# A change to a kernel

A Trainium2 kernel in Tile for eight cores. Each change is traced through the code before it is run; then its result is given, and at the end why.

## The inputs

From the reference program:

~~~python
D_MODEL = 1024
BATCH = 1
SEQ = 1024
DEPTH = 1
DEC_BATCH = 1
DEC_SEQ = 2048
PAST_LEN = 128
MIX_WIDTH = 2 * D_MODEL
W_A = MIX_WIDTH // 2
W_B = MIX_WIDTH - W_A
CHUNK = 128
A_HEADS = 4
A_HEAD_DIM = W_A // A_HEADS
B_GROUP_CH = 16
B_GROUPS = W_B // B_GROUP_CH
B_STATE = 64
N_DIR = 2
PROJ_COLS = 3 * W_A + 2 * W_B
EPS = 1e-6
DT_MIN = 1e-3
DT_MAX = 1e-1
kernel_name = "hymba_gmlp_s5_bidir_encoder"
_drawn_inputs = setup_float32
def setup_float32(seed: int = 0) -> dict:
    key = jax.random.key(0)
    ks = jax.random.split(key, 24)
    f32 = jnp.float32
    x_prompt = jax.random.normal(ks[0], (BATCH, SEQ, D_MODEL), f32)
    x_sample = jax.random.normal(ks[1], (DEC_BATCH, DEC_SEQ, D_MODEL), f32)
    norm_g = 1.0 + 0.05 * jax.random.normal(ks[2], (DEPTH, D_MODEL), f32)
    w_in = jax.random.normal(ks[3], (DEPTH, D_MODEL, PROJ_COLS), f32) * D_MODEL ** -0.5
    ln_g = 1.0 + 0.05 * jax.random.normal(ks[4], (DEPTH, W_A), f32)
    ln_b = 0.02 * jax.random.normal(ks[5], (DEPTH, W_A), f32)
    w_s = jax.random.normal(ks[6], (DEPTH, A_HEADS, CHUNK, CHUNK), f32) * CHUNK ** -0.5
    b_s = 1.0 + 0.1 * jax.random.normal(ks[7], (DEPTH, A_HEADS, CHUNK), f32)
    shp = (DEPTH, N_DIR, B_GROUPS, B_STATE)
    lam_re = -0.5 + 0.01 * jax.random.normal(ks[8], shp, f32)
    lam_im = math.pi * jnp.arange(B_STATE, dtype=f32) + 0.01 * jax.random.normal(ks[9], shp, f32)
    log_dt = jax.random.uniform(ks[10], (DEPTH, N_DIR, B_GROUPS), f32,
                                math.log(DT_MIN), math.log(DT_MAX))
    bshp = (DEPTH, N_DIR, B_GROUPS, B_STATE, B_GROUP_CH)
    b_re = jax.random.normal(ks[11], bshp, f32) * (2 * B_GROUP_CH) ** -0.5
    b_im = jax.random.normal(ks[12], bshp, f32) * (2 * B_GROUP_CH) ** -0.5
    cshp = (DEPTH, N_DIR, B_GROUPS, B_GROUP_CH, B_STATE)
    c_re = jax.random.normal(ks[13], cshp, f32) * (2 * B_STATE) ** -0.5
    c_im = jax.random.normal(ks[14], cshp, f32) * (2 * B_STATE) ** -0.5
    d_skip = jax.random.normal(ks[15], (DEPTH, W_B), f32)
    w_glu = jax.random.normal(ks[16], (DEPTH, W_B, W_B), f32) * W_B ** -0.5
    b_glu = 0.02 * jax.random.normal(ks[17], (DEPTH, W_B), f32)
    w_out = jax.random.normal(ks[18], (DEPTH, MIX_WIDTH, D_MODEL), f32) * MIX_WIDTH ** -0.5
    final_g = 1.0 + 0.05 * jax.random.normal(ks[19], (D_MODEL,), f32)
    return {"x_prompt": x_prompt, "x_sample": x_sample, "norm_g": norm_g, "w_in": w_in,
            "ln_g": ln_g, "ln_b": ln_b, "w_s": w_s, "b_s": b_s,
            "lam_re": lam_re, "lam_im": lam_im, "log_dt": log_dt,
            "b_re": b_re, "b_im": b_im, "c_re": c_re, "c_im": c_im,
            "d_skip": d_skip, "w_glu": w_glu, "b_glu": b_glu, "w_out": w_out,
            "final_g": final_g}
def setup_float32(seed=0):
    import zlib
    import numpy as np
    out = dict(_drawn_inputs(seed))
    spreads = {}
    factors = {'ln_g': 4.592,
     'ln_b': 8.0,
     'lam_re': 64.0,
     'lam_im': 38.792,
     'log_dt': 39.864,
     'b_re': 55.056,
     'b_im': 55.0,
     'c_re': 55.032,
     'c_im': 55.112,
     'b_glu': 64.0,
     'b_s': 3.395,
     'w_glu': 2.717}
    for name, (base, spread) in spreads.items():
        noise = np.random.default_rng([zlib.crc32(name.encode()), seed]).standard_normal(out[name].shape)
        drawn = base * np.exp(spread * noise) if base else spread * noise
        out[name] = __import__('jax').numpy.asarray(drawn.astype(out[name].dtype))
    for name, factor in factors.items():
        out[name] = (out[name] * factor).astype(out[name].dtype)
    return out
def setup_inputs():
    return {k: jnp.asarray(v).astype(jnp.bfloat16) for k, v in setup_float32(0).items()}
~~~

## The kernel

This version passes the check below. Parts that the changes do not touch are left out, as marked.

~~~python
import math
from concourse import bass, mybir
from concourse.masks import make_identity
from concourse.kernels.custom_comms.mesh import tile_mesh_einops_device
from concourse.kernels.custom_comms.operand import DstId, remote_transfer
from concourse.libnrt import PhysicalAddress, get_dma_mask_from_physical, logical_to_physical_core_id
BF = mybir.dt.bfloat16
F32 = mybir.dt.float32
ACT = mybir.ActivationFunctionType
ALU = mybir.AluOpType
AX = mybir.AxisListType
GROUPS = [list(range(8))]
ALL = ("core_a", "core_b", "hbm")
EPS = 1e-6
MAGIC = 12582912.0
def input_shard_spec():
    return {
        "x_prompt": (None, ALL, None),
        "x_sample": (None, ALL, None),
        "lam_re": (None, None, ALL, None),
        "lam_im": (None, None, ALL, None),
        "log_dt": (None, None, ALL),
# ... lines 23 to 28 left out
def kernel(tc, ins, outs):
    ET = mybir.EngineType
    with tc.manual_schedule(engines={ET.PE, ET.Activation, ET.SP, ET.Pool, ET.DVE}):
        build(tc, ins, outs)
def build(tc, ins, outs):
    nc = tc.nc
    P = 128
    V, G, S = nc.vector, nc.gpsimd, nc.scalar
    from contextlib import ExitStack
    with ExitStack() as es:
        wp = es.enter_context(tc.sbuf_pool(name="w", bufs=1))
        sp = es.enter_context(tc.sbuf_pool(name="s", bufs=1))
        rot = es.enter_context(tc.sbuf_pool(name="rot", bufs=2))
        ps = es.enter_context(tc.psum_pool(name="ps", bufs=1))
        dr = es.enter_context(tc.tile_pool(name="dr", bufs=1, space=bass.MemoryType.DRAM))
        def st(shape, dt=BF, name=None):
            return sp.tile(shape, dt, name=name)
        def s8(name, w=8):
            return st([P, w], F32, name=name)
        def tt(o, a, b, op, e=V):
            e.tensor_tensor(o, a, b, op=op)
        def psum(tag, shape, dt=F32, bufs=1):
            return ps.tile(shape, dt, name=tag, tag=tag, bufs=bufs)
        w_in = ins["w_in"][0, :, :].rearrange("(k p) c -> p k c", p=P)
        def load_w(name, src, c0, tag, pieces=2, e=nc.sync):
            t = wp.tile([P, 8, 1024], BF, name=name, tag=tag)
            n = 1024 // pieces
            for i in range(pieces):
                e.dma_start(out=t[:, :, n * i : n * i + n], in_=src[:, :, c0 + n * i : c0 + n * i + n])
            return t
        x_sb = sp.tile([P, 3, 1024], BF, name="x_sb", tag="XS")
        S.dma_start(out=x_sb[:, 0, :], in_=ins["x_prompt"][0, :, :])
        w_x = wp.tile([P, 8, 1024], BF, name="w_x", tag="wA")
# ... lines 62 to 65 left out
        wsn = sp.tile([P, 4, P], BF, name="wsn", tag="WSN")
# ... lines 67 to 94 left out
        w_v = wp.tile([P, 8, 1024], BF, name="w_v", tag="wC")
# ... lines 96 to 107 left out
        def rstd_of(dst, src, scale, bias, tag):
            t = rot.tile([P, 1], F32, name="rs_" + tag)
            V.tensor_scalar(t[:], src, scale, bias, op0=ALU.mult, op1=ALU.add)
            G.tensor_tensor(dst, t[:], mhalf[:], op=ALU.pow)
        hT = sp.tile([P, 8, 384], BF, name="hT", tag="T3")
# ... lines 113 to 115 left out
        def sq_x(j):
            ss = rot.tile([P, 1], F32, name="ss")
            junk = rot.tile([P, 1024], BF, name="junk", tag="ob", bufs=1)
            S.activation(junk[:], x_sb[:, j, :], ACT.Square, accum_out=ss[:])
            return ss
        def rs_x(ss):
            rs = rot.tile([P, 1], F32, name="rs")
            rstd_of(rs[:], ss[:], 1.0 / 1024, EPS, "x")
            return rs
        def nrm_x(j, rs):
            xn = rot.tile([P, 1024], BF, name="xn", tag="xn")
            V.tensor_scalar(xn[:], x_sb[:, j, :], rs[:], None, op0=ALU.mult)
            return xn
        def tr_x(j, xn):
            tp = psum("tp", [P, 8, P], BF) if j == 2 else psum("y", [P, 8, P], BF, bufs=2)
            for k in range(8):
                nc.tensor.transpose(tp[:, k, :], xn[:, k * P : (k + 1) * P], ident[:])
            return tp
        def ev_x(j, tp):
            V.tensor_tensor(
                hT[:, :, j * P : (j + 1) * P], tp[:], ng.unsqueeze(2).to_broadcast([P, 8, P]), op=ALU.mult
            )
        xb = sp.tile([P, 3, 1024], BF, name="xb", tag="T1")
        def x_b(i, j):
            pt = psum("mm", [P, 512], bufs=3)
            for k in range(8):
                nc.tensor.matmul(
                    pt[:], hT[:, k, j * P : (j + 1) * P], w_x[:, k, 512 * i : 512 * i + 512],
                    start=k == 0, stop=k == 7,
                )
            S.copy(xb[:, j, 512 * i : 512 * i + 512], pt[:])
        warm = psum("u", [P, P], F32, bufs=2)
        def warm_up(n):
            for i in range(n):
                nc.tensor.matmul(warm[:], ident[:], ident[:], start=True, stop=True)
# ... lines 151 to 199 left out
        tt(angk[:, :, 0:16], kk[:], bc(fr_[:], 16), ALU.mult)
        V.tensor_copy(angk[:, :, 16:17], fr_[:].unsqueeze(2))
        x_b(0, 0)
        tp2 = tr_x(2, xn2)
# ... lines 204 to 206 left out
        ck = st([P, 8, 17], F32, name="ck")
        V.tensor_scalar(n1k[:], angk[:], MAGIC, None, op0=ALU.add)
        V.scalar_tensor_tensor(n1k[:], n1k[:], MAGIC, angk[:], op0=ALU.subtract, op1=ALU.subtract)
        phi = s8("phi")
        V.tensor_scalar(phi[:], fr_[:], 8.0, None, op0=ALU.mult)
        V.tensor_scalar(nf[:], phi[:], MAGIC, None, op0=ALU.add)
        V.scalar_tensor_tensor(phi[:], nf[:], MAGIC, phi[:], op0=ALU.subtract, op1=ALU.subtract)
        V.tensor_scalar(phi[:, 0:4], phi[:, 0:4], -1.0, None, op0=ALU.mult)
        den, t8 = s8("den"), s8("t8")
        tt(den[:], lre, lre, ALU.mult)
        tt(t8[:], lim, lim, ALU.mult)
        tt(den[:], den[:], t8[:], ALU.add)
        V.reciprocal(den[:], den[:])
        S.activation(sk[:], n1k[:], ACT.Sin, scale=-6.2831845)
# ... lines 221 to 223 left out
        tabc = sp.tile([P, 8, 256], BF, name="tabc", tag="TC")
        tabs = sp.tile([P, 8, 256], BF, name="tabs", tag="TS")
        angt = sp.tile([P, 6, 256], F32, name="angt", tag="uT")
        angu = sp.tile([P, 2, 256], F32, name="angu", tag="yT0")
        angs = {d: angt[:, n] if n < 6 else angu[:, n - 6] for n, d in enumerate((0, 4, 1, 5, 2, 6, 3, 7))}
        rnd = {}
        def table_ang(d):
            S.mul(angs[d], kidx[:], phi[:, d : d + 1])
            rnd[d] = rot.tile([P, 256], F32, name="rnd", tag=("a1", "a2")[d // 4])
            S.activation(rnd[d][:], kidx[:], ACT.Identity, scale=phi[:, d : d + 1], bias=magic[:])
        def table_arg(d):
            V.scalar_tensor_tensor(angs[d], rnd[d][:], MAGIC, angs[d], op0=ALU.subtract, op1=ALU.subtract)
        def table_sin(d):
            S.activation(tabs[:, d, :], angs[d], ACT.Sin, scale=-6.2831845)
            S.activation(angs[d], angs[d], ACT.Sin, scale=3.1415925)
            S.activation(angs[d], angs[d], ACT.Square)
            if d % 4:
                table_cos(d, G)
        def table_cos(d, e):
            e.tensor_scalar(tabc[:, d, :], angs[d], -2.0, 1.0, op0=ALU.mult, op1=ALU.add)
        x_b(0, 1)
        table_ang(0)
        x_b(0, 2)
        cps = psum("y", [P, 2, P], BF, bufs=2)
        for i in range(2):
            nc.tensor.transpose(cps[:, i, :], cnat[:, i, :], ident[:])
        x_b(1, 0)
        xall_p = dr.tile([1024, P], BF, name="xall_p")
        xall_s = dr.tile([2048, P], BF, name="xall_s")
        tile_mesh_einops_device(
            tc, xall_p[:], xb[:, 0, :], rearrange="R p (S c) -> S (R p) c", sizes={"S": 8},
            replica_groups=GROUPS, stream="xp",
        )
        table_ang(4)
        table_ang(1)
        xk = sp.tile([P, 3, 1024], BF, name="xk", tag="T2")
        tt(ck[:], ck[:], ck[:], ALU.mult)
        h2 = s8("h2")
        V.tensor_scalar(h2[:], ck[:, :, 16], 2.0, None, op0=ALU.mult)
        V.tensor_scalar(ck[:], ck[:], -2.0, 1.0, op0=ALU.mult, op1=ALU.add)
        pr = st([P, 8, 17], F32, name="pr")
        pi = st([P, 8, 17], F32, name="pi")
        tt(pr[:], magk[:], ck[:], ALU.mult)
        tt(pi[:], magk[:], sk[:], ALU.mult)
        npi = st([P, 8, 8], F32, name="npi")
        V.tensor_scalar(npi[:], pi[:, :, 8:16], -1.0, None, op0=ALU.mult)
        cT = st([P, 2, 8, 16], F32, name="cT")
        crn = st([P, 2, 8, 16], name="crn")
        V.tensor_copy(cT[:, 0].rearrange("p x c -> p (x c)"), cps[:, 0])
        V.tensor_scalar(cT[:, 1].rearrange("p x c -> p (x c)"), cps[:, 1], -1.0, None, op0=ALU.mult)
        V.tensor_copy(crn[:], cT[:])
        nr, ni, fr, fi = s8("nr"), pi[:, :, 16], s8("fr"), s8("fi")
        V.scalar_tensor_tensor(nr[:], magk[:, :, 16], 1.0, th[:], op0=ALU.add, op1=ALU.mult)
        tt(nr[:], nr[:], ck[:, :, 16], ALU.mult)
        tt(nr[:], nr[:], h2[:], ALU.subtract)
        tt(fr[:], nr[:], lre, ALU.mult)
        tt(t8[:], ni, lim, ALU.mult)
        tt(fr[:], fr[:], t8[:], ALU.add)
        tt(fr[:], fr[:], den[:], ALU.mult)
        tt(fi[:], ni, lre, ALU.mult)
# ... lines 284 to 292 left out
        tt(tb[:], bnat[:, 0], bc(fi[:], 16), ALU.mult)
        tt(bb[:, 1], bb[:, 1], tb[:], ALU.add)
        def outer(dst, a, b_, e, pair, halves, parts=(0, 1)):
            for h in halves:
                r = slice(4 * h, 4 * h + 4)
                ar_, ai_ = (t[:, r].unsqueeze(3).to_broadcast([P, 4, 8, 16]) for t in a)
                br_, bi_ = (b_[:, i, r].unsqueeze(2).to_broadcast([P, 4, 8, 16]) for i in range(2))
                for i in parts:
                    ta, tb2 = pair()
                    e.tensor_tensor(ta, ar_, (br_, bi_)[i], op=ALU.mult)
                    e.tensor_tensor(tb2, ai_, (bi_, br_)[i], op=ALU.mult)
                    e.tensor_tensor(dst[:, i, r], ta, tb2, op=(ALU.subtract, ALU.add)[i])
        win = sp.tile([P, 2, 8, 8, 16], BF, name="win", tag="W4")
        og = sp.tile([P, 2, 4, 8, 16], F32, name="og", tag="zbT")
        pair_v = lambda: [rot.tile([P, 4, 8, 16], F32, name="ov", tag="xr")[:] for _ in range(2)]
# ... lines 308 to 323 left out
        def b_blk():
            G.memset(bblk[:], 0.0)
            for g in range(2):
                r = slice(64 * g, 64 * g + 64)
                G.tensor_copy(bblk[r, :, :, g, :], bb[r])
        tile_mesh_einops_device(
            tc, xall_s[:].rearrange("(r j p) c -> r j p c", r=8, j=2), xb[:, 1:3, :],
            rearrange="R p j (S c) -> S R j p c", sizes={"S": 8}, replica_groups=GROUPS, stream="xs",
        )
        nc.sync.dma_start(out=xk[:, 0, :], in_=xall_p[:].rearrange("(k s) c -> k (s c)", s=8))
        nc.sync.dma_start(out=w_v[:, :, 0:512], in_=w_in[:, :, 1024:1536])
        nc.sync.dma_start(out=xk[:, 1:3, :], in_=xall_s[:].rearrange("(t k s) c -> k t (s c)", t=2, s=8))
        w_zb = load_w("w_zb", w_in, 4096, "wA")
        nc.sync.dma_start(out=w_v[:, :, 512:1024], in_=w_in[:, :, 1536:2048])
        nc.sync.dma_start(out=vec2[8:9, :], in_=ins["d_skip"][:, :])
        nc.sync.dma_start(out=vec2[0:8, :], in_=ins["b_glu"][0, :].rearrange("(k p) -> k p", p=P))
        nc.sync.dma_start(out=wsn[:], in_=ins["w_s"][0, :, :, :].rearrange("h p q -> p h q"))
        lng_b = sp.tile([P, 1024], BF, name="lng_b", tag="W4")
        nc.sync.dma_start(out=lng_b[:], in_=ins["ln_g"][:, :].to_broadcast([P, 1024]))
        lnb2 = st([2, 1024], name="lnb2")
        rank2 = st([2, 4, P], name="rank2")
        G.memset(lnb2[:], 1.0)
        nc.sync.dma_start(out=lnb2[0:1, :], in_=ins["ln_b"][:, :])
        nc.sync.dma_start(out=rank2[1:2], in_=ins["b_s"][:, :, :])
        nc.sync.dma_start(out=fg_b[:], in_=ins["final_g"][:].unsqueeze(0).to_broadcast([P, 1024]))
        for g in range(2):
            nc.sync.dma_start(
                out=x_sb[64 * g : 64 * g + 64, 2, :].rearrange("p (h c) -> p h c", h=2),
                in_=ins["x_sample"][0, P : 2 * P, 512 * g : 512 * g + 512].rearrange("(h t) c -> t h c", h=2),
            )
        pair = st([P, P], F32, name="pair")
        tt(pair[:, 0:64], ident[:, 0:64], ident[:, 64:128], ALU.add, G)
        G.tensor_copy(pair[:, 64:128], pair[:, 0:64])
        fgh = []
        def load_fgh():
            t = sp.tile([P, 512], BF, name="fgh", tag="WSN")
            for g in range(2):
                nc.sync.dma_start(
                    out=t[64 * g : 64 * g + 64, :],
                    in_=ins["final_g"][512 * g : 512 * g + 512].unsqueeze(0).to_broadcast([64, 512]),
                )
            fgh.append(t)
        ones = st([P, 1], name="ones")
        G.memset(ones[:], 1.0)
        def late_vec():
            vps2 = psum("y", [P, 32], BF, bufs=2)
            nc.tensor.transpose(vps2[:, 0:9], vec2[0:9, :], ident[32:41, 32:41])
            V.tensor_scalar(vt[:, 32:40], vps2[:, 0:8], 0.5, None, op0=ALU.mult)
            V.tensor_copy(vt[:, 40:41], vps2[:, 8:9])
        outer(wout, (pr[:, :, 8:16], npi[:]), cT, G, pair_g, (1,))
# ... lines 374 to 379 left out
        def win_T(i):
            wt = psum("y", [P, 8, P], BF, bufs=2)
            for d in range(8):
                nc.tensor.transpose(wt[:, d, :], win[:, i, d].rearrange("p s c -> p (s c)"), ident[:])
            S.copy(winT[:, i], wt[:])
        kdr = dr.tile([P, 240], BF, name="kdr")
        toep = st([P, 8, P], name="toep")
        def lags():
            kps = psum("mm", [P, 240], bufs=3)
            for r in range(4):
                o = kps[32 * r : 32 * r + 32, :]
# ... lines 391 to 393 left out
                for i in range(2):
                    mm = [
                        (o[:, 0:112], lb[i], wout[:, i, 4 + r, 1:8, :].rearrange("p t c -> p (t c)")),
                        (o[:, 112:128], lb[i], crn[:, i, 4 + r, :]),
                        (o[:, 112:128], lf[i], crn[:, i, r, :]),
                        (o[:, 128:240], lf[i], wout[:, i, r, 0:7, :].rearrange("p t c -> p (t c)")),
                    ]
                    for n, (oo, l, rr) in enumerate(mm):
                        nc.tensor.matmul(
                            oo, l, rr, start=first, stop=i == 1 and n == 3,
                            skip_group_check=True, tile_position=(0, 32 * r),
                        )
# ... lines 406 to 408 left out
            V.scalar_tensor_tensor(
                kall[:, 112:128], mask16[:], dsk, kps[:, 112:128], op0=ALU.mult, op1=ALU.add
            )
            nc.sync.dma_start(out=kdr[:], in_=kall[:])
            for s in range(8):
                nc.sync.dma_start(
                    out=toep[16 * s : 16 * s + 16, :, :],
                    in_=kdr[:, 16 * (7 - s) : 16 * (7 - s) + 128].rearrange("(g c) f -> c g f", c=16),
                )
        X8 = sp.tile([P, 8, 384], BF, name="X8", tag="X8")
        xgs = {}
        def x_g(t):
            xg = xgs[t] = rot.tile([P, 8, 8, 16], BF, name="xg", tag="xn")
            S.copy(xg[:], xk[:, t, :].rearrange("k (s g c) -> k g s c", s=8, c=16))
        def x_8(t):
            tp = psum("y", [P, 8, P], BF, bufs=2)
            xg = xgs[t]
            for g in range(8):
                nc.tensor.transpose(tp[:, g, :], xg[:, g].rearrange("k s c -> k (s c)"), ident[:])
            V.tensor_copy(X8[:, :, t * P : (t + 1) * P], tp[:])
        def scan(seq, r, before_h=None):
            k0, n, c0 = ((0, 128, 2), (128, 256, 134))[seq]
            ub = rot.tile([P, 2, 2, n], BF, name="ub", tag="ub", bufs=3)
            for d in range(2):
                dp = d * 4 + r
                up = psum("u", [P, 2, 256], bufs=2)
                for g in range(2):
                    for i in range(2):
                        nc.tensor.matmul(
                            up[64 * g : 64 * g + 64, i, 0:n],
                            winT[:, i, dp, 64 * g : 64 * g + 64],
                            X8[:, 2 * r + g, k0 : k0 + n],
                            start=i == 0, stop=i == 1, skip_group_check=True, tile_position=(0, 64 * g),
                        )
                S.copy(ub[:, :, d, :], up[:, :, 0:n])
            tc_, ts_ = (t[:].rearrange("p (d r) k -> p d r k", d=2)[:, :, r, 0:n] for t in (tabc, tabs))
            a1 = rot.tile([P, 2, n], BF, name="a1", tag="a1")
            a2 = rot.tile([P, 2, n], BF, name="a2", tag="a2")
            if seq == 0 and r == 0:
                table_cos(0, V)
                table_cos(4, V)
            gg = rot.tile([P, 2, 2, n], BF, name="up_", tag="up_")
            tt(a1[:], ub[:, 0], tc_, ALU.mult)
            tt(a2[:], ub[:, 1], ts_, ALU.mult)
            tt(gg[:, 0], a1[:], a2[:], ALU.add)
            tt(a1[:], ub[:, 1], tc_, ALU.mult)
            tt(a2[:], ub[:, 0], ts_, ALU.mult)
            tt(gg[:, 1], a1[:], a2[:], ALU.subtract)
            for i in range(2):
                for d in range(2):
# ... lines 459 to 462 left out
                    V.tensor_tensor_scan(
                        o, rho[:, dp : dp + 1].to_broadcast([P, n]), o, 0.0, op0=ALU.mult, op1=ALU.add
                    )
            if before_h:
                before_h()
            for i, op in ((0, ALU.subtract), (1, ALU.add)):
                b1 = rot.tile([P, 2, n], BF, name="b1", tag="b1")
                b2 = rot.tile([P, 2, n], BF, name="b2", tag="b2")
# ... lines 471 to 475 left out
        def y_out(t):
            yp = [psum("y", [P, 4, P], bufs=2) for _ in range(2)]
            for g in range(8):
                nc.tensor.matmul(
                    yp[g % 2][:, g // 2, :], X8[:, g, t * P : (t + 1) * P], toep[:, g, :],
                    start=g < 2, stop=False, skip_group_check=True,
                )
            c0 = 2 if t == 0 else 134 + (t - 1) * P
            for r in range(4):
                for d in range(2):
                    cc = c0 - 1 if d == 0 else c0 + 1
                    for i in range(2):
                        for g in range(2):
                            rows = slice(64 * g, 64 * g + 64)
                            nc.tensor.matmul(
                                yp[g][:, r, :], hb[rows, i, d * 4 + r, cc : cc + P],
                                wout[rows, i, d * 4 + r].rearrange("p t c -> p (t c)"),
                                start=False, stop=r == 3 and d == 1 and i == 1, skip_group_check=True,
                                tile_position=(64 * g, 0),
                            )
            yk = yks[t] = rot.tile([P, 8, P], BF, name="yk", tag="yk")
# ... lines 497 to 501 left out
        def y_T(t):
            if t == 0:
                yTs[0] = sp.tile([P, 1, 1024], BF, name="yT0", tag="yT0")
            if t == 1:
                yTs[1] = sp.tile([P, 2, 1024], BF, name="yT1", tag="TC")
            yT = yTs[min(t, 1)]
            tp = psum("tp", [P, 8, P], BF)
            for s in range(8):
                nc.tensor.transpose(tp[:, s, :], yks[t][:, s, :], ident[:])
            S.mul(yT[:, max(t - 1, 0), :].rearrange("c (k s) -> c k s", s=8), tp[:].rearrange("c s k -> c k s"), 0.5)
        gyall = sp.tile([P, 3072], BF, name="gyall", tag="T2")
        gyp = gyall[:, 0:1024].rearrange("p (s f) -> p s f", s=8)
        gys = gyall[:, 1024:3072].rearrange("p (s f) -> p s f", s=8)
        def send_y(seq):
            src = yTs[seq][:].rearrange("c t f -> c (t f)")
            tile_mesh_einops_device(
                tc, (gyp, gys)[seq][:], src.rearrange("c (s f) -> c s f", s=8),
                rearrange="R P S F -> S P R F", replica_groups=GROUPS, stream=f"y{seq}",
            )
        uT = sp.tile([P, 8, 384], BF, name="uT", tag="uT")
        zT = st([P, 8, 384], name="zT")
        zbT = st([P, 8, 384], name="zbT")
        def proj_T(w, c, func, dst):
            pt = psum("mm", [P, 384], bufs=3)
            for k in range(8):
                nc.tensor.matmul(pt[:], w[:, k, c * P : (c + 1) * P], hT[:, k, :], start=k == 0, stop=k == 7)
            S.activation(dst[:, c, :], pt[:], func)
        vn = sp.tile([P, 3, 1024], BF, name="vn", tag="T1")
        gvs = {}
        def proj_v(j, i):
            if i == 0:
                gvs[j] = (
                    rot.tile([P, 1024], F32, name="gv", tag="xr"), rot.tile([P, 2, 6], F32, name="bst")
                )
            gv, bst = gvs[j]
            pt = psum("mm", [P, 512], bufs=3)
            for k in range(8):
                nc.tensor.matmul(
                    pt[:], hT[:, k, j * P : (j + 1) * P], w_v[:, k, 512 * i : 512 * i + 512],
                    start=k == 0, stop=k == 7,
                )
            S.activation(gv[:, 512 * i : 512 * i + 512], pt[:], ACT.Gelu_apprx_tanh)
            V.bn_stats(bst[:, i, :], gv[:, 512 * i : 512 * i + 512])
            if i == 1:
                mv = rot.tile([P, 2], F32, name="mv")
                V.bn_aggr(mv[:], bst[:].rearrange("p a b -> p (a b)"))
                rv = rot.tile([P, 1], F32, name="rv")
                rstd_of(rv[:], mv[:, 1:2], 1.0, EPS, "v")
                nm = rot.tile([P, 1], F32, name="nm")
                V.tensor_scalar(nm[:], mv[:, 0:1], rv[:], -1.0, op0=ALU.mult, op1=ALU.mult)
                lns[j] = gv, rv, nm
        lns = {}
        def ln_v(j):
            gv, rv, nm = lns[j]
            S.activation(gv[:], gv[:], ACT.Identity, scale=rv[:], bias=nm[:])
            G.tensor_tensor(vn[:, j, :], gv[:], lng_b[:], op=ALU.mult)
        wsT = st([P, 4, P], name="wsT")
        def spatial():
            tp = psum("tp", [P, 4, P], BF)
            for h in range(4):
                nc.tensor.transpose(tp[:, h, :], wsn[:, h, :], ident[:])
            S.copy(wsT[:], tp[:])
        def row_sums():
            rsp = psum("mm", [1, 512], bufs=3)
            nc.tensor.matmul(rsp[:], ones[:], wsT[:].rearrange("p h q -> p (h q)"), start=True, stop=True)
            S.copy(rank2[0:1], rsp[:].rearrange("o (h q) -> o h q", h=4))
        def gmlp(c, j0, j1):
            n = j1 - j0
            sv = psum("mm", [P, n * P], bufs=3)
            nc.tensor.matmul(
                sv[:].rearrange("p (j q) -> p j q", j=n), lnb2[:, c * P : (c + 1) * P],
                rank2[:, c // 2].unsqueeze(1).to_broadcast([2, n, P]),
                start=True, stop=False, skip_group_check=True,
            )
            for j in range(n):
                nc.tensor.matmul(
                    sv[:, j * P : (j + 1) * P], vn[:, j0 + j, c * P : (c + 1) * P], wsT[:, c // 2, :],
                    start=False, stop=j == n - 1, skip_group_check=True,
                )
            cols = uT[:, c, j0 * P : j1 * P]
            tt(cols, sv[:], cols, ALU.mult)
        ybT = sp.tile([P, 8, 384], BF, name="ybT", tag="T3")
        def glu_mm(seq, c, sg):
            gy, n = ((gyp, 128), (gys, 256))[seq]
            pt = psum("mm", [P, n], bufs=3)
            for k in range(8):
                nc.tensor.matmul(pt[:], wl["g"][:, k, c * P : (c + 1) * P], gy[:, k, :], start=k == 0, stop=k == 7)
            S.activation(sg, pt[:], ACT.Tanh, bias=bgl[:, c : c + 1])
        def glu_gate(seq, c0, c1, sg):
            gy, t0, t1 = ((gyp, 0, 128), (gys, 128, 384))[seq]
            yb = ybT[:, c0:c1, t0:t1]
            V.scalar_tensor_tensor(yb, sg, 1.0, gy[:, c0:c1, :], op0=ALU.add, op1=ALU.mult)
            tt(yb, yb, zbT[:, c0:c1, t0:t1], ALU.mult)
        def glu0():
            sg = rot.tile([P, 8, 128], F32, name="sg0", tag="xr")
            for c in range(8):
                glu_mm(0, c, sg[:, c, :])
            glu_gate(0, 0, 8, sg[:])
        def glu1(c):
            sg = rot.tile([P, 1, 256], F32, name="sg", tag="sg")
            glu_mm(1, c, sg[:, 0, :])
            glu_gate(1, c, c + 1, sg[:])
        def out_tile(j, between=None):
            fin = wp.tile([P, 8, 1024], BF, name="fin", tag=["wD", "wB"][j])
            with tc.collective(
                replica_groups=GROUPS, shared_outs=[fin[:]], sems=2, stream=f"o{j}"
            ) as tcc:
                ob = out_rows(j, between)
                send_to_root(tc, tcc, fin[:], ob, tcc.sems)
            for arm in tc.SwitchCoreId([mybir.EngineType.SP]):
                if arm.logical % 8 == 0:
                    if j == 0:
                        dst = outs[0][0, :, :].rearrange("(r p) d -> p r d", p=P)
                    else:
                        dst = outs[1][0, :, :].rearrange("(r j p) d -> p j r d", j=2, p=P)[:, j - 1]
                    nc.sync.dma_start(out=dst[:, 0], in_=ob[:])
                    for a, b in ((1, 4), (4, 8)):
                        nc.sync.dma_start(out=dst[:, a:b], in_=fin[:, a:b])
        def out_rows(j, between):
            xr = rot.tile([P, 1024], F32, name="xr", tag="xr")
            xf = sp.tile([P, 1024], F32, name="xf", tag="TS")
            ssh = rot.tile([P, 3], F32, name="ssh")
            cuts = (0, 512, 896, 1024)
            for i in range(3):
                h = slice(cuts[i], cuts[i + 1])
                n = cuts[i + 1] - cuts[i]
                pt = psum("mm", [P, n], bufs=3)
                for k in range(16):
                    src = uT if k < 8 else ybT
                    nc.tensor.matmul(
                        pt[:], src[:, k % 8, j * P : (j + 1) * P], w_o[k // 8][:, k % 8, h],
                        start=k == 0, stop=k == 15,
                    )
                tt(xr[:, h], pt[:], x_sb[:, j, h], ALU.add)
                junk = rot.tile([P, n], BF, name="junk2", tag="ob", bufs=1)
                S.activation(junk[:], xr[:, h], ACT.Square, accum_out=ssh[:, i : i + 1])
                tt(xf[:, h], xr[:, h], fg_b[:, h], ALU.mult, G)
                if i == 1:
                    s01 = rot.tile([P, 1], F32, name="s01")
                    tt(s01[:], ssh[:, 0:1], ssh[:, 1:2], ALU.add)
                    V.tensor_scalar(s01[:], s01[:], 1.0 / 1024, EPS, op0=ALU.mult, op1=ALU.add)
                if i < 2 and between:
                    between[i]()
            rs = rot.tile([P, 1], F32, name="rs2")
            rstd_of(rs[:], ssh[:, 2:3], 1.0 / 1024, s01[:], "o")
            ob = rot.tile([P, 1024], BF, name="ob", tag="xn")
            V.tensor_scalar(ob[:, 0:512], xf[:, 0:512], rs[:], None, op0=ALU.mult)
            V.tensor_scalar(ob[:, 512:1024], xf[:, 512:1024], rs[:], None, op0=ALU.mult)
            return ob
        def out_last():
            fin = wp.tile([P, 2, 8, 512], BF, name="fin2", tag="wD")
            xf2 = sp.tile([P, 2, 512], F32, name="xf2", tag="TS")
            obs = []
            with tc.collective(
                replica_groups=GROUPS, shared_outs=[fin[:]], sems=4, stream="o2"
            ) as tcc:
                for h in range(2):
                    obs.append(out_half(h, xf2))
                    send_to_root(tc, tcc, fin[:, h], obs[h], tcc.sems[2 * h : 2 * h + 2])
            for arm in tc.SwitchCoreId([mybir.EngineType.SP, mybir.EngineType.Activation]):
                if arm.logical % 8 == 0:
                    for h in range(2):
                        dst = outs[1][0, :, :].rearrange("(r j h t) c -> j h t r c", r=8, j=2, h=2)[1, h]
                        for a, b in ((0, 1), (1, 4), (4, 8)):
                            for g, e in enumerate((nc.sync, S)):
                                rows = slice(64 * g, 64 * g + 64)
                                src = fin[rows, h, a:b] if a else obs[h][rows].unsqueeze(1)
                                e.dma_start(out=dst[:, a:b, 512 * g : 512 * g + 512], in_=src)
        def out_half(h, xf2):
            t0 = 256 + 64 * h
            xr = rot.tile([P, 512], F32, name="xr", tag="xr")
            xf = xf2[:, h]
            ssh = rot.tile([P, 2], F32, name="ssh2")
            pss = psum("y", [P, 1], bufs=2)
            cuts = (0, 384, 512)
            for i in range(2):
                w = slice(cuts[i], cuts[i + 1])
                n = cuts[i + 1] - cuts[i]
                pt = psum("mm", [P, n], bufs=3)
                for k in range(16):
                    src = uT if k < 8 else ybT
                    for g in range(2):
                        nc.tensor.matmul(
                            pt[64 * g : 64 * g + 64, :], src[:, k % 8, t0 : t0 + 64],
                            w_o[k // 8][:, k % 8, 512 * g + w.start : 512 * g + w.stop],
                            start=k == 0, stop=k == 15, skip_group_check=True, tile_position=(0, 64 * g),
                        )
                tt(xr[:, w], pt[:], x_sb[:, 2, 512 * h + w.start : 512 * h + w.stop], ALU.add)
                junk = rot.tile([P, n], BF, name="junk2", tag="ob", bufs=1)
                S.activation(junk[:], xr[:, w], ACT.Square, accum_out=ssh[:, i : i + 1])
                tt(xf[:, w], xr[:, w], fgh[0][:, w], ALU.mult)
            for i in range(2):
                nc.tensor.matmul(pss[:], pair[:], ssh[:, i : i + 1], start=i == 0, stop=i == 1)
            rs = rot.tile([P, 1], F32, name="rs2")
            rstd_of(rs[:], pss[:], 1.0 / 1024, EPS, "o")
            ob = rot.tile([P, 512], BF, name="ob", tag="xn")
            V.tensor_scalar(ob[:, 0:256], xf[:, 0:256], rs[:], None, op0=ALU.mult)
            S.mul(ob[:, 256:512], xf[:, 256:512], rs[:])
            return ob
        dense = [lambda c=c: proj_T(w_z, c, ACT.Silu, zT) for c in range(8)]
        dense += [lambda c=c: proj_T(w_zb, c, ACT.Silu, zbT) for c in range(8)]
        dense += [lambda j=j, i=i: proj_v(j, i) for j in range(3) for i in range(2)]
        u_ = [lambda c=c: proj_T(wl["u"], c, ACT.Gelu_apprx_tanh, uT) for c in range(8)]
        dense += u_
        wo_src = ins["w_out"][0, :, :].rearrange("(k p) c -> p k c", p=P)
        w_o, wl = [], {}
        def load_ug():
            wl["u"] = load_w("w_u", w_in, 0, "wD")
            wl["g"] = load_w("w_g", ins["w_glu"][0, :, :].rearrange("(k p) c -> p k c", p=P), 0, "wB", 1)
        at = {
            2: [lambda: x_g(0)],
            3: [lambda: table_sin(1)],
            4: [lambda: win_T(0), b_blk],
            5: [lambda: win_T(1), lambda: x_8(0)],
            6: [lambda: scan(0, 0), lambda: table_sin(5)],
            7: [lambda: (table_arg(2), table_arg(6), table_ang(3)), lambda: x_g(1)],
            8: [lambda: scan(0, 1), lambda: table_sin(2), lambda: (table_ang(7), table_arg(3), table_arg(7))],
            9: [lambda: table_sin(6), lambda: x_g(2), load_ug],
            10: [lambda: x_8(1), late_vec],
            11: [lambda: scan(0, 2), lambda: table_sin(3)],
            12: [lags, lambda: x_8(2), lambda: table_sin(7)],
            13: [lambda: scan(0, 3)],
            14: [spatial],
            15: [lambda: scan(1, 0), row_sums],
            16: [lambda: w_o.append(load_w("w_o0", wo_src[:, 0:8, :], 0, "wA", 1))],
            19: [lambda: scan(1, 1, lambda: ln_v(0))],
            20: [lambda: y_out(0)],
            22: [
                lambda: y_T(0),
                lambda: send_y(0),
                lambda: scan(1, 2),
            ],
            23: [lambda: ln_v(1)],
            24: [lambda: ln_v(2)],
            25: [lambda: scan(1, 3)],
            27: [lambda: w_o.append(load_w("w_o1", wo_src[:, 8:16, :], 0, "wC", 1, S)), load_fgh],
        }
        for n, f in enumerate(dense):
            for g in at.get(n, ()):
                g()
            f()
        for c in range(8):
            tt(uT[:, c, :], uT[:, c, :], zT[:, c, :], ALU.mult)
        glu0()
        y_out(1)
        for c in range(0, 4):
            gmlp(c, 0, 1)
        y_out(2)
        y_T(1)
        for c in range(4, 8):
            gmlp(c, 0, 1)
        y_T(2)
        send_y(1)
        def gmlps(c0, c1):
            for c in range(c0, c1):
                gmlp(c, 1, 3)
        gmlps(0, 2)
        out_tile(0, [lambda: gmlps(2, 5), lambda: gmlps(5, 8)])
        for c in range(8):
            glu1(c)
        out_tile(1)
        out_last()
def rev(a):
    n = a.shape[-1]
    (ps_, pn), (s, _) = a.ap
    return bass.AP(a.tensor, a.offset + (n - 1) * s, [[ps_, pn], [-s, n]])
def send_to_root(tc, tcc, fin, ob, sems):
    for arm in tc.SwitchCoreId([mybir.EngineType.Pool]):
        rank = arm.logical % 8
        phys = [
            logical_to_physical_core_id(arm.logical - rank + r, arm.node_id_4, trn_type="TRN2")
            for r in range(8)
        ]
        masks = [get_dma_mask_from_physical(p, phys[0]) for p in phys]
        pa = PhysicalAddress.from_phys(phys[0], node_id=arm.node_id_4)
        if rank:
            tcc.remote_dma_fused(
                [
                    remote_transfer(
                        dst_ids=[DstId(rid=pa.rid, pnc=pa.pnc)],
                        dma_engine_mask=masks[rank],
                        remote_sem=sems[rank // 4].sem,
                        src=ob[:],
                        dst=fin[:, rank],
                    )
                ]
            )
        else:
            tcc.wait_entry_barrier(synchronizes=[fin])
            for h, (a, b) in enumerate(((1, 4), (4, 8))):
                tcc.wait_inc(
                    sems[h], sum(m.bit_count() for m in masks[a:b]), acquire=[fin[:, a:b]]
                )
~~~

## The check

Each version is built for the chip and then run in the instruction-level simulator with its race detector on. The run must end, and the outputs must be finite and agree with the reference within bounds. A version can fail by a data race, a semaphore race, a deadlock, NaN or inf, wrong values, a read of memory that it has not written, or a refusal by the build. The simulator fills memory that was never written with NaN and refuses most reads of bytes that still belong to an earlier tile. Tile gives a tile its slot at its first write; tiles of one tag take their slots in the order in which the code first writes them, while other ready work may be reordered; a deadlock over slots is found when the kernel is built.

## Change 1, to the kernel above

~~~diff
--- before.py
+++ after.py
@@ -601,23 +601,21 @@
             sg = rot.tile([P, 1, 256], F32, name="sg", tag="sg")
             glu_mm(1, c, sg[:, 0, :])
             glu_gate(1, c, c + 1, sg[:])
-        def out_tile(j, between=None):
-            fin = wp.tile([P, 8, 1024], BF, name="fin", tag=["wD", "wB"][j])
+        def write_rows(dst, ob, fin):
+            nc.sync.dma_start(out=dst[:, 0], in_=ob[:])
+            for a, b in ((1, 4), (4, 8)):
+                nc.sync.dma_start(out=dst[:, a:b], in_=fin[:, a:b])
+        def out_first(between):
+            fin = wp.tile([P, 8, 1024], BF, name="fin", tag="wD")
             with tc.collective(
-                replica_groups=GROUPS, shared_outs=[fin[:]], sems=2, stream=f"o{j}"
+                replica_groups=GROUPS, shared_outs=[fin[:]], sems=2, stream="o0"
             ) as tcc:
-                ob = out_rows(j, between)
+                ob = out_rows(0, between)
                 send_to_root(tc, tcc, fin[:], ob, tcc.sems)
             for arm in tc.SwitchCoreId([mybir.EngineType.SP]):
                 if arm.logical % 8 == 0:
-                    if j == 0:
-                        dst = outs[0][0, :, :].rearrange("(r p) d -> p r d", p=P)
-                    else:
-                        dst = outs[1][0, :, :].rearrange("(r j p) d -> p j r d", j=2, p=P)[:, j - 1]
-                    nc.sync.dma_start(out=dst[:, 0], in_=ob[:])
-                    for a, b in ((1, 4), (4, 8)):
-                        nc.sync.dma_start(out=dst[:, a:b], in_=fin[:, a:b])
-        def out_rows(j, between):
+                    write_rows(outs[0][0, :, :].rearrange("(r p) d -> p r d", p=P), ob, fin)
+        def out_rows(j, between=None):
             xr = rot.tile([P, 1024], F32, name="xr", tag="xr")
             xf = sp.tile([P, 1024], F32, name="xf", tag="TS")
             ssh = rot.tile([P, 3], F32, name="ssh")
@@ -648,56 +646,71 @@
             V.tensor_scalar(ob[:, 0:512], xf[:, 0:512], rs[:], None, op0=ALU.mult)
             V.tensor_scalar(ob[:, 512:1024], xf[:, 512:1024], rs[:], None, op0=ALU.mult)
             return ob
-        def out_last():
-            fin = wp.tile([P, 2, 8, 512], BF, name="fin2", tag="wD")
-            xf2 = sp.tile([P, 2, 512], F32, name="xf2", tag="TS")
-            obs = []
+        def out_rest():
+            fin1 = wp.tile([P, 8, 1024], BF, name="fin1", tag="wB")
+            fin2 = wp.tile([P, 2, 8, 512], BF, name="fin2", tag="wD")
             with tc.collective(
-                replica_groups=GROUPS, shared_outs=[fin[:]], sems=4, stream="o2"
+                replica_groups=GROUPS, shared_outs=[fin1[:], fin2[:]], sems=6, stream="o1"
             ) as tcc:
-                for h in range(2):
-                    obs.append(out_half(h, xf2))
-                    send_to_root(tc, tcc, fin[:, h], obs[h], tcc.sems[2 * h : 2 * h + 2])
+                ob = out_rows(1)
+                send_to_root(tc, tcc, fin1[:], ob, tcc.sems[0:2])
+                xf2 = sp.tile([P, 2, 512], F32, name="xf2", tag="TS")
+                obs = []
+                def send_half(h):
+                    send_to_root(tc, tcc, fin2[:, h], obs[h], tcc.sems[2 + 2 * h : 4 + 2 * h])
+                out_halves(xf2, obs, send_half)
+            rows1 = outs[1][0, :, :].rearrange("(r j p) d -> p j r d", j=2, p=P)
             for arm in tc.SwitchCoreId([mybir.EngineType.SP, mybir.EngineType.Activation]):
                 if arm.logical % 8 == 0:
+                    write_rows(rows1[:, 0], ob, fin1)
                     for h in range(2):
                         dst = outs[1][0, :, :].rearrange("(r j h t) c -> j h t r c", r=8, j=2, h=2)[1, h]
                         for a, b in ((0, 1), (1, 4), (4, 8)):
                             for g, e in enumerate((nc.sync, S)):
                                 rows = slice(64 * g, 64 * g + 64)
-                                src = fin[rows, h, a:b] if a else obs[h][rows].unsqueeze(1)
+                                src = fin2[rows, h, a:b] if a else obs[h][rows].unsqueeze(1)
                                 e.dma_start(out=dst[:, a:b, 512 * g : 512 * g + 512], in_=src)
-        def out_half(h, xf2):
-            t0 = 256 + 64 * h
-            xr = rot.tile([P, 512], F32, name="xr", tag="xr")
-            xf = xf2[:, h]
-            ssh = rot.tile([P, 2], F32, name="ssh2")
-            pss = psum("y", [P, 1], bufs=2)
+        def out_halves(xf2, obs, send):
             cuts = (0, 384, 512)
-            for i in range(2):
-                w = slice(cuts[i], cuts[i + 1])
-                n = cuts[i + 1] - cuts[i]
-                pt = psum("mm", [P, n], bufs=3)
-                for k in range(16):
+            def mms(h, i, pt, ks):
+                w0, w1, t0 = cuts[i], cuts[i + 1], 256 + 64 * h
+                for k in ks:
                     src = uT if k < 8 else ybT
                     for g in range(2):
                         nc.tensor.matmul(
                             pt[64 * g : 64 * g + 64, :], src[:, k % 8, t0 : t0 + 64],
-                            w_o[k // 8][:, k % 8, 512 * g + w.start : 512 * g + w.stop],
+                            w_o[k // 8][:, k % 8, 512 * g + w0 : 512 * g + w1],
                             start=k == 0, stop=k == 15, skip_group_check=True, tile_position=(0, 64 * g),
                         )
-                tt(xr[:, w], pt[:], x_sb[:, 2, 512 * h + w.start : 512 * h + w.stop], ALU.add)
-                junk = rot.tile([P, n], BF, name="junk2", tag="ob", bufs=1)
-                S.activation(junk[:], xr[:, w], ACT.Square, accum_out=ssh[:, i : i + 1])
-                tt(xf[:, w], xr[:, w], fgh[0][:, w], ALU.mult)
-            for i in range(2):
-                nc.tensor.matmul(pss[:], pair[:], ssh[:, i : i + 1], start=i == 0, stop=i == 1)
-            rs = rot.tile([P, 1], F32, name="rs2")
-            rstd_of(rs[:], pss[:], 1.0 / 1024, EPS, "o")
-            ob = rot.tile([P, 512], BF, name="ob", tag="xn")
-            V.tensor_scalar(ob[:, 0:256], xf[:, 0:256], rs[:], None, op0=ALU.mult)
-            S.mul(ob[:, 256:512], xf[:, 256:512], rs[:])
-            return ob
+            def finish(h, ssh):
+                pss = psum("y", [P, 1], bufs=2)
+                for i in range(2):
+                    nc.tensor.matmul(pss[:], pair[:], ssh[:, i : i + 1], start=i == 0, stop=i == 1)
+                rs = rot.tile([P, 1], F32, name="rs2")
+                rstd_of(rs[:], pss[:], 1.0 / 1024, EPS, "o")
+                ob = rot.tile([P, 512], BF, name="ob", tag="xn")
+                V.tensor_scalar(ob[:, 0:256], xf2[:, h, 0:256], rs[:], None, op0=ALU.mult)
+                S.mul(ob[:, 256:512], xf2[:, h, 256:512], rs[:])
+                obs.append(ob)
+                send(h)
+            prev = None
+            for h in range(2):
+                xr = rot.tile([P, 512], F32, name="xr", tag="xr")
+                ssh = rot.tile([P, 2], F32, name="ssh2")
+                for i in range(2):
+                    w = slice(cuts[i], cuts[i + 1])
+                    n = cuts[i + 1] - cuts[i]
+                    pt = psum("mm", [P, n], bufs=3)
+                    mms(h, i, pt, range(8))
+                    if prev and i == 0:
+                        finish(*prev)
+                    mms(h, i, pt, range(8, 16))
+                    tt(xr[:, w], pt[:], x_sb[:, 2, 512 * h + w.start : 512 * h + w.stop], ALU.add)
+                    junk = rot.tile([P, n], BF, name="junk2", tag="ob", bufs=1)
+                    S.activation(junk[:], xr[:, w], ACT.Square, accum_out=ssh[:, i : i + 1])
+                    tt(xf2[:, h, w], xr[:, w], fgh[0][:, w], ALU.mult)
+                prev = h, ssh
+            finish(*prev)
         dense = [lambda c=c: proj_T(w_z, c, ACT.Silu, zT) for c in range(8)]
         dense += [lambda c=c: proj_T(w_zb, c, ACT.Silu, zbT) for c in range(8)]
         dense += [lambda j=j, i=i: proj_v(j, i) for j in range(3) for i in range(2)]
@@ -756,11 +769,10 @@
             for c in range(c0, c1):
                 gmlp(c, 1, 3)
         gmlps(0, 2)
-        out_tile(0, [lambda: gmlps(2, 5), lambda: gmlps(5, 8)])
+        out_first([lambda: gmlps(2, 5), lambda: gmlps(5, 8)])
         for c in range(8):
             glu1(c)
-        out_tile(1)
-        out_last()
+        out_rest()
 def rev(a):
     n = a.shape[-1]
     (ps_, pn), (s, _) = a.ap
~~~

### Trace

1. Hunks in order.
- `out_tile` becomes `write_rows` (three SP DMAs) and `out_first` (tag `wD`, stream `o0`, `sems=2`). `out_rows` gets `between=None`.
- `out_last` becomes `out_rest`: `fin1` in tag `wB`, `fin2` in tag `wD`, one collective `o1` with two shared outputs and `sems=6`. Rows of j = 1 and both halves are sent inside it, and one SP plus Activation switch follows it.
- `out_half` becomes `out_halves`: `mms`, `finish`, `prev`. Tags touched include `xn`, `xr`, `ob`, `TS`, and PSUM `mm` and `y`.
- The driver calls `out_first`, the eight `glu1`, then `out_rest`.

2. `out_first`. `fin` is `[P, 8, 1024]` in `wD`, which held `w_u`, last read by `u_`, traced earlier. `dst` for j = 0 is the same expression, and `write_rows` issues the same slices 0, 1:4, 4:8. `if i < 2 and between` takes None for j = 1. Nothing changes here.

3. Semaphore counts. `tcc.sems[0:2]` go to rows 1; `send_half(0)` takes `sems[2:4]`, `send_half(1)` takes `sems[4:6]`. Six are declared. Within a send, rank // 4 picks 0 for ranks 1 to 3 and 1 for ranks 4 to 7, and the root waits on the mask sums of 1:4 and 4:8. The slices are disjoint, so no two sends share a semaphore. This closes.

4. Weight slots. Is `wB` free for `fin1`? It held `w_g`, last read by `glu_mm(1, 7, ...)`, traced before `out_rest`. Is `wD` free for `fin2`? Its last user is `fin` of `o0`, read by `write_rows` in the SP switch of `out_first`, also traced earlier. The entry barrier now covers both outputs; both prior users come earlier in program order, so neither waits on anything in `o1`. How the builder treats a two-entry `shared_outs` is not printed. No fault is shown here.

5. `finish` and its interleave. For h = 0 `prev` is None, so both mm groups run whole: 384 columns, then 128. For h = 1, i = 0: `mms(..., range(8))`, then `finish(0, ssh)`, then `range(8, 16)`. Does the `pss` group break the open group in `pt`? `pt` is a tile of tag `mm` and `pss` one of tag `y`; two live PSUM tiles have different banks, and the Trainium skill says `first_mm` clears bits only in the bank of its own output. The open accumulation survives. The two column tiles g = 0 and 1 start at partitions 0 and 64, so their zero regions are different quadrants. `start=k == 0` and `stop=k == 15` still fall once per group.

6. Reads in `finish`. `ssh` has both columns written by the two `accum_out` activations; `xf2[:, h]` is written over 0:384 and 384:512 before either half of `ob` is formed. `xf2` in `TS` follows `xf` of `out_rows(1)`, whose last readers are the two `V.tensor_scalar` into `ob`. Tag `xr` has two slots: the `xr` of `out_rows(1)`, half 0, half 1; the third waits for the first, whose last readers precede it. These close.

7. Tag `xn`: who holds its slots? `rot` has `bufs=2`, and no `bufs` is given in `ob = rot.tile([P, 1024], BF, name="ob", tag="xn")` or in `ob = rot.tile([P, 512], BF, name="ob", tag="xn")`. The tiles of `out_rest` in write order are:
- `ob` of `out_rows(1)`: call its slot A. The other slot, B, holds the `ob` of `o0`, released after the switch of `out_first`.
- `obs[0]`, written in `finish(0, ...)`: slot B.
- `obs[1]`, written in `finish(1, ...)`: slot A or B again, so it must wait until the `ob` of rows 1 or `obs[0]` is released.

What are the readers of that `ob`? `send_to_root(tc, tcc, fin1[:], ob, tcc.sems[0:2])`, and `write_rows(rows1[:, 0], ob, fin1)`, whose first line is `nc.sync.dma_start(out=dst[:, 0], in_=ob[:])`. The second is traced after the collective, that is after `out_halves` has written `obs[1]`. So three `xn` tiles are live over two slots at the write of `obs[1]`.

8. Could the late read run early and free slot A? Taken alone, the DMA of `ob` needs only `ob`, and SP could issue it while VectorE stands at `obs[1]`. But it lies inside `for arm in tc.SwitchCoreId([mybir.EngineType.SP, mybir.EngineType.Activation])`. Conditional control flow in this language is scheduled as one unit, and the same arm reads `obs[h][rows].unsqueeze(1)` for h = 1. The unit therefore needs `obs[1]` written. Its Activation part also follows, on that engine's fixed order under `manual_schedule`, the `S.mul(ob[:, 256:512], xf2[:, h, 256:512], rs[:])` that writes half of `obs[1]`. The cycle is:
- `obs[1]` first write waits for release of rows-1 `ob` or of `obs[0]`;
- either release waits for the reads in the switch, `write_rows` for the one and `obs[h][rows].unsqueeze(1)` for the other;
- the switch waits for `obs[1]`.

Nothing printed lets either release come before the switch.

9. Did the version before have this cycle? There `out_tile(1)` held its own SP switch, which read its `ob` before `out_last` wrote anything. `obs[0]` and `obs[1]` were then the only two live `xn` tiles, so two slots were enough. Merging the collectives and moving `write_rows` behind `out_halves` adds the third live tile. The count of three against two therefore agrees with the passing code.

10. Remaining places. Tag `ob` (junk) has one slot and each junk tile is dead after its activation. Tag `mm` has three slots and at most one open `pt` beside one being read. In the switch, `fin1` slices follow the root's `wait_inc` with `acquire=[fin[:, a:b]]`. `rows1[:, 0]` has shape p, r, d, the same as the old `[:, j - 1]` with j = 1. `fin2` of 2 × 8 × 512 is 16 KiB per partition, equal to the old tile. No second fault appears.

11. Weighing. A scheduler that split the switch per engine could escape it through the early SP DMA, but the block also reads `obs[1]` and is one unit. The forecast is a deadlock over slots found while the kernel is built, at the first write of `obs[1]`, before any value is computed.

Verdict before the run: it deadlocks (chance of passing: 7 in 100).

### Result

The version deadlocked.

~~~text
concourse.bass_interp.DeadlockException: Deadlock detected!
Tile ob_4249 (needed by I-4251, InstActivation from kernel.py::693) is waiting for a slot of tag 'xn' of pool 'rot' (bufs=2); all of that tag's slots are held by ob_2794, ob_3541.
If the tiles on a line above must be live at the same time, raise bufs= for their tag or give some of them another tag.
Core 0, ins I-4252, BassTileSwitchBlock from kernel.py::781 deadlocked waiting for instruction I-4251, InstActivation from kernel.py::693 to complete in instruction I-4252
Core 0, ins I-4252, BassTileSwitchBlock from kernel.py::781 deadlocked waiting for instruction I-4250, InstTensorScalarPtr from kernel.py::692 to complete in instruction I-4252
Core 0, ins I-4893, BassTileSwitchBlock from kernel.py::663 deadlocked waiting for instruction I-4849, InstEventSemaphore from kernel.py::802 to complete in instruction I-4893
Core 0, ins I-4893, BassTileSwitchBlock from kernel.py::663 deadlocked waiting for instruction I-4547, InstRemoteWaitInc from kernel.py::804 to complete in instruction I-4893
Core 0, ins I-4893, BassTileSwitchBlock from kernel.py::663 deadlocked waiting for instruction I-4799, InstRemoteWaitInc from kernel.py::804 to complete in instruction I-4893
Core 0, ins I-4893, BassTileSwitchBlock from kernel.py::663 deadlocked waiting for instruction I-4749, InstEventSemaphore from kernel.py::802 to complete in instruction I-4893
Core 0, ins I-4893, Bas
~~~

## Trying a fix

Step 7 found it: `ob_4249` is `obs[1]`, and `ob_2794` and `ob_3541` hold the two `xn` slots (`bufs=2`). I-4251 is its `S.mul`. The message is cut. The halves need two other slots; `yk` has two, free after `y_T(2)`.

~~~diff
--- before.py
+++ after.py
@@ -689,5 +689,5 @@
                 rs = rot.tile([P, 1], F32, name="rs2")
                 rstd_of(rs[:], pss[:], 1.0 / 1024, EPS, "o")
-                ob = rot.tile([P, 512], BF, name="ob", tag="xn")
+                ob = rot.tile([P, 512], BF, name="ob", tag="yk")
                 V.tensor_scalar(ob[:, 0:256], xf2[:, h, 0:256], rs[:], None, op0=ALU.mult)
                 S.mul(ob[:, 256:512], xf2[:, h, 256:512], rs[:])
~~~

Each half takes one `yk` slot, whose earlier tiles were last read in `y_T`, so no write of a half waits for the last switch. A half needs 1 KiB per partition and the slot has 2 KiB, so the space total stays. The risk left is a second fault that the first hid, mainly in the one entry barrier over `fin1` and `fin2`. That weighs moderately, as the printed counts and readers close. Chance of passing: 85 in 100.

The patched version passed the check.

The run confirms the slot cure and shows no second fault; the patched version was not run on a chip. The patch cures the fault for the check: the three live tiles now stand in two tags, and the merged collective stays as the change wanted it. That `yk` is free after `y_T(2)` rests partly on left-out lines, since any other use of that tag is not printed. No other printed place needs mending.

## Why change 1 failed

Two rules decide it: a slot comes free only after its tile's last reader, and a switch is scheduled as one unit. Here that reader stood in a switch which also needed the tile still waiting for a slot. In the passing kernel `out_tile(1)` ended with its own SP switch, traced before `out_last` took any `xn` tile, and that kept two slots enough.

On a chip. The build stops while the instructions are being ordered, so no program exists and nothing reaches a chip.

The trace in hindsight. The forecast was right. Step 7 decided it, by counting three `xn` tiles against two slots, and step 8 closed the cycle through the joint switch. Both hold.

The result settles the doubt in steps 8 and 11 whether the SP read could leave the switch early: it did not. The patched version keeps `shared_outs=[fin1[:], fin2[:]]` with `sems=6`, so the two-output question left open in step 4 is settled for the check only. The cycle does not need the Activation order that step 8 adds.

To carry over. When two output stages are merged and the read of an earlier stage's tile moves into one later switch block, count the tiles of each rotating tag that stay live until that block against `bufs`. If the block also reads the tile that lacks a slot, the wait closes into a cycle.
